# A change to a kernel

A Trainium2 kernel in Tile. Each change is traced through the code before it is run; then its result is given, and at the end why.

## The inputs

From the reference program:

~~~python
D_MODEL = 2048
BATCH = 1
SEQ = 256
DEPTH = 1
GRID_W = 64
CTX_LEN = 256
EPS = 1e-6
ATT_HEADS = 16
ATT_KV_HEADS = 4
ATT_GROUP = ATT_HEADS // ATT_KV_HEADS
ATT_HEAD_DIM = 128
ATT_WIDTH = ATT_HEADS * ATT_HEAD_DIM
ATT_KV_WIDTH = ATT_KV_HEADS * ATT_HEAD_DIM
WINDOW = 128
Q_BLOCK = 128
ROPE_BASE = 10000.0
HG_HEADS = 16
HG_EXPAND = 128
HG_HEAD_V = 128
HG_FDIM = HG_HEADS * HG_EXPAND
HG_VDIM = HG_HEADS * HG_HEAD_V
CHUNK = 64
LB_REST_INIT = 1.5
N_BRANCH = 2
OFF_ATT_Q = 0
OFF_ATT_K = OFF_ATT_Q + ATT_WIDTH
OFF_ATT_V = OFF_ATT_K + ATT_KV_WIDTH
OFF_ATT_G = OFF_ATT_V + ATT_KV_WIDTH
OFF_HG_Q = OFF_ATT_G + ATT_WIDTH
OFF_HG_FF = OFF_HG_Q + HG_FDIM
OFF_HG_FB = OFF_HG_FF + HG_FDIM
OFF_HG_I = OFF_HG_FB + HG_FDIM
OFF_HG_G = OFF_HG_I + HG_VDIM
OFF_MERGE = OFF_HG_G + HG_VDIM
IN_COLS = OFF_MERGE + N_BRANCH * D_MODEL
kernel_name = 'hybrid_hgrn2_swa_sink_block'
_drawn_inputs = setup_inputs
def setup_inputs(seed: int = 0) -> dict:
    key = jax.random.key(seed)
    ks = jax.random.split(key, 17)
    f32 = jnp.float32
    nrm = lambda k, shape: jax.random.normal(k, shape, dtype=f32)
    return {
        'x': nrm(ks[0], (BATCH, SEQ, D_MODEL)),
        'c': nrm(ks[1], (BATCH, D_MODEL)),
        'ctx': nrm(ks[2], (BATCH, CTX_LEN, D_MODEL)),
        'c_ctx': nrm(ks[3], (D_MODEL,)),
        'w_ada': nrm(ks[4], (DEPTH, D_MODEL, 3 * D_MODEL)) * (0.5 * D_MODEL ** -0.5),
        'b_ada': nrm(ks[5], (DEPTH, 3 * D_MODEL)) * 0.02,
        'norm_gain': 1.0 + 0.02 * nrm(ks[6], (DEPTH, D_MODEL)),
        'w_in': nrm(ks[7], (DEPTH, D_MODEL, IN_COLS)) * D_MODEL ** -0.5,
        'b_merge': nrm(ks[8], (DEPTH, N_BRANCH, D_MODEL)) * 0.02,
        'lb_logits_fwd': (0.1 * nrm(ks[9], (DEPTH + 1, HG_FDIM))).at[-1].add(LB_REST_INIT),
        'lb_logits_bwd': (0.1 * nrm(ks[10], (DEPTH + 1, HG_FDIM))).at[-1].add(LB_REST_INIT),
        'hgrn_norm_gain': 1.0 + 0.02 * nrm(ks[11], (DEPTH, HG_VDIM)),
        'w_o_hgrn': nrm(ks[12], (DEPTH, HG_VDIM, D_MODEL)) * HG_VDIM ** -0.5,
        'sink_logits': nrm(ks[13], (DEPTH, ATT_HEADS)) * 0.5,
        'w_o_attn': nrm(ks[14], (DEPTH, ATT_WIDTH, D_MODEL)) * ATT_WIDTH ** -0.5,
        'w_out': nrm(ks[15], (DEPTH, D_MODEL, D_MODEL)) * D_MODEL ** -0.5,
        'final_norm_gain': 1.0 + 0.02 * nrm(ks[16], (D_MODEL,)),
    }
def setup_inputs(seed=0):
    import zlib
    import numpy as np
    out = dict(_drawn_inputs(seed))
    spreads = {}
    factors = {'ctx': 6.502,
     'c_ctx': 3.121,
     'b_ada': 5.965,
     'norm_gain': 8.0,
     'b_merge': 21.596,
     'lb_logits_fwd': 2.936,
     'lb_logits_bwd': 2.984,
     'hgrn_norm_gain': 39.943,
     'sink_logits': 8.0,
     'final_norm_gain': 8.418}
    for name, (base, spread) in spreads.items():
        noise = np.random.default_rng([zlib.crc32(name.encode()), seed]).standard_normal(out[name].shape)
        drawn = base * np.exp(spread * noise) if base else spread * noise
        out[name] = jnp.asarray(drawn.astype(out[name].dtype))
    for name, factor in factors.items():
        out[name] = (out[name] * factor).astype(out[name].dtype)
    return out
~~~

## The kernel

This version passes the check below. Parts that the changes do not touch are left out, as marked.

~~~python
from contextlib import ExitStack
import concourse.bass as bass
import concourse.tile as tile
from concourse import mybir
from concourse._compat import with_exitstack
F32 = mybir.dt.float32
F32R = mybir.dt.float32r
U8 = mybir.dt.uint8
AF = mybir.ActivationFunctionType
ALU = mybir.AluOpType
PSUM = bass.MemoryType.PSUM
P = 128
D = 2048
T = 256
KT = D // P
HD = 128
EPS = 1e-6
NEG = -3.0e38
PRIO = 100000
C_Q, C_K, C_V, C_G = 0, 2048, 2560, 3072
C_HQ, C_FF, C_FB, C_HI, C_HG = 5120, 7168, 9216, 11264, 13312
C_MA, C_MB = 15360, 17408
# ... lines 23 to 29 left out
def block_kernel(ctx: ExitStack, tc: tile.TileContext, x, c, cx, c_ctx, w_ada, b_ada, norm_gain, w_in,
                 b_merge, lb_f, lb_b, hg_gain, w_oh, sink, w_oa, w_out, fin_gain, cst, msk, out):
    nc = tc.nc
    pe, act, dve, pool = nc.tensor, nc.scalar, nc.vector, nc.gpsimd
    def pl(name, bufs=1, **kw):
        return tc.tile_pool(name=name, bufs=bufs, **kw)
    few = ctx.enter_context(pl("few", side="right"))
    fp = ctx.enter_context(pl("fp", side="right"))
    pad = ctx.enter_context(pl("pad"))
    base = ctx.enter_context(pl("base"))
    wp = ctx.enter_context(pl("wp"))
    pj = ctx.enter_context(pl("pj", 4, space=PSUM))
    ps = ctx.enter_context(pl("ps", 1, space=PSUM))
    dram = ctx.enter_context(pl("dram", space=bass.MemoryType.DRAM))
    def row_bcast(src, n):
        return bass.AP(src.tensor, src.offset, [[0, P], [1, n]])
    def wload(w, row0, nk, col0, ncol, rp=None):
        raw = (rp or wp).tile([P, 1024], F32, tag="raw", name="raw", bufs=8 if rp else 5)
        rv = raw[:, : len(col0) * nk * ncol].rearrange("p (g k c) -> p g k c", g=len(col0), k=nk)
# ... lines 49 to 55 stand in the diff
        h = wp.tile([P, 1024], F32R, tag="wh", name="wh", bufs=3)
# ... lines 57 to 63 stand in the diff
        return parts if isinstance(col0, tuple) else parts[0]
    def mm3(o, s, m, first, last):
        pe.matmul(o, s[0], m[0], start=first, stop=False)
        pe.matmul(o, s[0], m[1], start=False, stop=False)
        pe.matmul(o, s[1], m[0], start=False, stop=last)
# ... lines 69 to 76 left out
    def proj_tok_g(w, col0, src, toks):
        banks = [bank() for _ in toks]
        for k0 in range(0, KT, 2):
            h, lo = wchunk(w, k0 * P, 2, col0, 512)
            mm_high_first([(banks[i], src(k0 + j, t), (h[:, j, :], lo[:, j, :]), k0 + j == 0, k0 + j == KT - 1)
                           for j in range(2) for i, t in enumerate(toks)])
            yield len(toks) * 6 * 512
        return banks
    def result(g):
        while True:
            try:
                next(g)
            except StopIteration as e:
                return e.value
    def proj_tok(*a):
        return result(proj_tok_g(*a))
# ... lines 93 to 106 left out
    def proj_col_x_g(w, col0):
        banks = [bank() for _ in range(2)]
        for k0 in range(0, KT, 4):
            h, lo = wchunk(w, k0 * P, 4, col0, 256)
            parts = [(banks[i], slice(i * P, (i + 1) * P), j) for j in range(4) for i in range(2)]
            for o, cs_, j in parts:
                pe.matmul(o.rearrange("p (a t) -> p a t", a=2), h[:, j, cs_], xHL[:, :, k0 + j, :T],
                          start=k0 + j == 0, stop=False)
            for o, cs_, j in parts:
                pe.matmul(o[:, :T], lo[:, j, cs_], xH[:, k0 + j, :T], start=False, stop=k0 + j == KT - 1)
            yield 24 * T
        return banks
    def halves_sum(bank_, tag, bufs):
        o = base.tile([P, 512], F32, tag=tag, name="hsum", bufs=bufs)
        act.activation(o[:, :T], bank_[:, T:], AF.Copy)
# ... lines 122 to 130 left out
    xHL = base.tile([P, 2, KT, 512], F32R, tag="xHL", name="xHL")
# ... lines 132 to 142 left out
    def x_st(kt, t):
# ... lines 144 to 151 left out
    def gate_end(acc, g):
# ... lines 153 to 156 left out
        dve.tensor_reduce(red, tq.rearrange("p (q k) -> p q k", q=4), mybir.AxisListType.X, ALU.add)
        gv = gcol[:, 4 * g: 4 * g + 4]
        dve.tensor_tensor(gv, red, gv, op=ALU.add)
    def forget(banks, d, h0, F):
        for i in range(2):
            sg = base.tile([P, 512], F32, tag="sm", name="sg", bufs=3)
            act.activation(sg, banks[i], AF.Sigmoid)
            dve.tensor_scalar(F[:, i, :], sg, lbc[:, 2 + d, h0 + i: h0 + i + 1],
# ... lines 165 to 169 left out
    F_dr = [[dram.tile([P, 1024], F32, name=f"F{d}_{n}") for n in range(8)] for d in range(2)]
    v_dr = [[dram.tile([P, 1024], F32, name=f"v{g}_{t}") for t in range(2)] for g in range(4)]
    hg_dr = [dram.tile([P, 1024], F32, name=f"hg{g}") for g in range(4)]
    ma_dr = [dram.tile([P, 1024], F32, name=f"ma{n}") for n in range(4)]
    mb_dr = [dram.tile([P, 1024], F32, name=f"mb{n}") for n in range(4)]
    kv_dr = [[dram.tile([P, 1024], F32, name=f"kv{i}_{t}") for t in range(2)] for i in range(2)]
    qr_dr = [dram.tile([P, 1024], F32, name=f"qr{j}") for j in range(4)]
    q_dr = [[dram.tile([P, 1024], F32, name=f"q{j}_{z}") for z in range(2)] for j in range(4)]
    ag_dr = [dram.tile([P, 1024], F32, name=f"ag{j}") for j in range(4)]
    FIRST = (("F0", 2), ("F1", 1), ("F0", 2))
    with pl("st", reuse_waits="tile") as st:
        acc0 = fp.tile([P, 2, 512], F32, tag="acc", name="acc0")
        cT = acc0[:, 1, :].rearrange("p (k r) -> p k r", r=32)
        mod = st.tile([P, 2, KT, 2], F32, name="mod")
        rows = st.tile([48, P], F32, name="rows")
# ... lines 185 to 190 left out
        X = st.tile([P, 4, D], F32, name="X")
        rv = lambda a: a.rearrange("(r p) -> r p", p=P)
        with tc.high_priority(3 * PRIO):
            for i in range(4):
                nc.sync.dma_start(X[:, i, :], (x if i < 2 else cx)[(i % 2) * P: (i % 2 + 1) * P, :])
# ... lines 196 to 199 left out
            act.activation(csig, crow[:32], AF.Sigmoid)
# ... lines 201 to 207 left out
        nc.gpsimd.dma_start(rows[0:32, :], b_ada[0:4096].rearrange("(r p) -> r p", p=P))
        nc.gpsimd.dma_start(rows[32:48, :], rv(norm_gain))
        tp = ps.tile([P, 512], F32, tag="tp", name="tp")
        pe.transpose(tp[:, :48], rows, ident[:48, :48])
        dve.tensor_copy(cols[:, :48], tp[:, :48])
        dve.tensor_scalar(cols[:, 16:32], cols[:, 16:32], 1.0, None, op0=ALU.add)
        dgx = base.tile([P, 512], F32, tag="bb", name="dgx", bufs=2)
        ones = base.tile([P, 512], F32, tag="bb", name="onesx", bufs=2)[:, :P]
        pool.memset(ones, 1.0)
        rsb = acc0[:, 0, :]
        def turn_x(i):
            for n in range(4):
                junk = base.tile([P, 512], F32, tag="sm", name="junk", bufs=3)
                h = X[:, i, n * 512: (n + 1) * 512]
# ... lines 222 to 226 left out
            with tc.high_priority(PRIO):
                dve.tensor_reduce(ssx[:, i: i + 1], ssy[:, i, :], mybir.AxisListType.X, ALU.add)
                rstd_of(ssx[:, i: i + 1], D, rsx[:, i: i + 1])
                dve.tensor_scalar(dgx[:, i * P: (i + 1) * P], ident, rsx[:, i: i + 1], None, op0=ALU.mult)
            for n in range(4):
                blk = X[:, i, n * 512: (n + 1) * 512]
# ... lines 233 to 235 left out
                if n % 2:
                    act.activation(blk, tk, AF.Copy)
                else:
                    dve.tensor_copy(blk, tk)
        def spread_rs():
            pr_ = ps.tile([P, 512], F32, tag="al2", name="prs")
            pe.matmul(pr_, ones, dgx, start=True, stop=True)
            with tc.high_priority(2 * PRIO):
                act.activation(rsb, pr_, AF.Copy)
        def modulation(k, n):
            w = n * P
            pa = ps.tile([P, 512], F32, tag="al1", name="pa")
            for k0 in range(0, KT, 4):
                rv_ = st.tile([P, 2, 4, 256], F32, tag="raw", name="raw", bufs=4)[:, :, :, :w]
# ... lines 250 to 256 left out
            part = base.tile([P, 512], F32, tag="bb", name="part", bufs=2)
            with tc.high_priority(2 * PRIO):
                e = w if k == 0 else 2 * w
                act.activation(part[:, :e], pa[:, :e], AF.Copy)
# ... lines 261 to 267 left out
            with tc.high_priority(2 * PRIO):
                dve.tensor_reduce(red[:, : 2 * n], tq[:, : 2 * w].rearrange("p (q g r) -> p q r g", q=2 * n, g=4)
                                  [:, :, 0:2, :], mybir.AxisListType.X, ALU.add)
# ... lines 271 to 278 left out
        def modulate(kt, between=None, behind=None):
            xm = base.tile([P, 512], F32, tag="sm", name="xm", bufs=3)
            with tc.high_priority(2 * PRIO):
                for i, m in enumerate(halves(xm)):
                    xv_ = X[:, 2 * i: 2 * i + 2, kt * P: (kt + 1) * P]
# ... lines 284 to 311 left out
        def first_loads(u, k, n):
            raws[u] = [wload(w_in, k * P, n, (co,), nc_)[0][:, : n * nc_] for co, nc_ in ((C_FF, 512), (C_FB, 256))]
        def first_highs(u, n):
            tg, nb = FIRST[u % 3]
            f = [wp.tile([P, 1024], F32R, tag=tg_, name=tg_, bufs=3)[:, : n * 512] for tg_ in ("wh", "wl")]
            qt = fp.tile([P, 2, 512], F32R, tag=tg, name="wq", bufs=nb)
            q = [qt[:, r, : n * 256] for r in range(2)]
            for hl, raw in zip((f, q), raws[u]):
                act.activation(hl[0], raw, AF.Copy)
# ... lines 321 to 323 left out
            return [lambda hl=hl, raw=raw: dve.tensor_tensor(hl[1], raw, hl[0].bitcast(F32), op=ALU.subtract)
                    for hl, raw in zip((f, q), raws[u])]
        def first_pieces(first, u, k, n):
            for kt in range(k, k + n):
                last = kt == KT - 1
                parts = [[], [], []]
                for b in range(3):
                    h, lo = chunks[u][b]
                    for i in range(2):
                        cs_ = slice(i * P, (i + 1) * P)
                        parts[b].append((first[b][i], h[:, kt - k, cs_], lo[:, kt - k, cs_]))
# ... lines 335 to 353 left out
        def take(g, n):
            for _ in range(n):
                next(g, None)
# ... lines 357 to 368 left out
        with tc.manual_schedule(engines={mybir.EngineType.PE, mybir.EngineType.SP, mybir.EngineType.Activation,
# ... lines 370 to 384 left out
            for u, (k, n) in enumerate(UNITS):
# ... lines 386 to 394 left out
                for i, _ in enumerate(first_pieces(first, u, k, n)):
# ... lines 396 to 398 left out
        with tc.manual_schedule(engines={mybir.EngineType.PE, mybir.EngineType.SP}):
            for b, (d, h0) in enumerate(((0, 0), (1, 0), (0, 2))):
                tg, nb = FIRST[b]
                ff = fp.tile([P, 2, 512], F32, tag=tg, name="ff", bufs=nb)
                with tc.high_priority(2 * PRIO):
# ... lines 404 to 406 left out
        mkf = wp.tile([P, 1024], F32, tag="raw", name="mkf", bufs=5)[:, : 32 * len(LEVELS)]
# ... lines 408 to 414 left out
    def half(a, h):
        return a.rearrange("p (a h t) -> p a h t", a=2, h=2)[:, :, h, :]
    def pairs_of(a):
        return a.rearrange("p (a t) -> p a t", a=2)
# ... lines 419 to 431 stand in the diff
        fetch(0, 0)
        yield
        for g in range(4):
            for k0 in range(KT):
                gate_chunk(accT[:, 0, :], g, k0)
                if (g, k0) != (3, KT - 1):
                    fetch(g + (k0 + 1) // KT, (k0 + 1) % KT)
# ... lines 439 to 443 left out
        grow_ = base.tile([P, 512], F32, tag="sm", name="grow", bufs=3)
        act.activation(grow_[:KT, :P], tg[:KT, :P], AF.Copy)
        nc.gpsimd.dma_start(gate_rows, grow_[:KT, :P])
    with pl("sp", reuse_waits="tile") as sp:
        S = sp.tile([P, 2, 4, 8, T], F32R, name="S")
        t_at = [0]
        def tmp():
            t_at[0] ^= 1
            return sp.tile([P, 1024], F32, tag="T", name="T") if t_at[0] else \
                fp.tile([P, 1024], F32, tag="acc", name="T")
        def token_sums(g):
            def a(h, kh):
                return [X[:, 8 * kh + 4 * g: 8 * kh + 4 * g + 4, :].rearrange("p k (a h t) -> p k a h t", a=2, h=2)
                        [:, :, :, h, :].bitcast(F32) for X in (xH, xL)]
            def v(t):
                return t.rearrange("p (k a t) -> p k a t", k=4, a=2)
            def put(i, t):
                ks = slice(4 * g, 4 * g + 4)
                dst = [S[:, z, i, ks, :].rearrange("p k t -> p (k t)") for z in range(2)]
                act.activation(dst[0], t, AF.Copy)
                dve.tensor_tensor(dst[1], t, dst[0].bitcast(F32), op=ALU.subtract)
            def step(out, x_, y_, op):
                dve.tensor_tensor(out, x_, y_, op=op)
            a11, a12, a21, a22 = a(0, 0), a(0, 1), a(1, 0), a(1, 1)
            p, q = tmp(), tmp()
            step(v(p), a21[0], a22[0], ALU.add)
            step(v(q), a21[1], a22[1], ALU.add)
            step(p, p, q, ALU.add)
            put(0, p)
            step(v(q), v(p), a11[0], ALU.subtract)
            step(v(q), v(q), a11[1], ALU.subtract)
            put(1, q)
            for i, b in ((3, a12), (2, a22)):
                step(v(p), b[0], v(q), ALU.subtract)
                step(v(p), v(p), b[1], ALU.add)
                put(i, p)
# ... lines 480 to 485 left out
        def combos(b):
            def sub(o, x_, y_):
                with tc.high_priority(PRIO):
# ... lines 489 to 501 left out
        def two(src):
            h = wp.tile([P, 1024], F32R, tag="wh", name="wh", bufs=3)
            lo = wp.tile([P, 1024], F32R, tag="wl", name="wl", bufs=3)
            with tc.high_priority(PRIO):
                act.activation(h, src, AF.Copy)
                dve.tensor_tensor(lo, src, h.bitcast(F32), op=ALU.subtract)
            return h, lo
        def quad_col(d, h0):
            co = (C_FF, C_FB)[d] + h0 * HD
            b = {n: wload(w_in, 1024 * (n[0] == "2"), 8, (co + HD * (n[1] == "2"),), HD)[0]
# ... lines 512 to 514 left out
            sg = [base.tile([P, 512], F32, tag="sm", name="sg", bufs=3) for _ in range(2)]
            s15 = fp.tile([P, 2, 512], F32, tag="F1", name="s15")
            su = None
            def joined(m, s, dst):
                dve.tensor_tensor(s, m, s, op=ALU.add)
                dve.tensor_tensor(dst, pairs_of(s[:, :T]), pairs_of(s[:, T:]), op=ALU.add)
            for (i, _, mv), src in zip(ORDER, combos(b)):
# ... lines 522 to 529 left out
                with tc.high_priority(2 * PRIO):
                    if i < 2:
                        act.activation(s15[:, i, :], m_[i], AF.Copy)
                    elif i == 2:
                        su = base.tile([P, 512], F32, tag="bb", name="su", bufs=2)
                        act.activation(su, m_[0], AF.Copy)
                    elif i == 3:
                        joined(m_[1], su, half(sg[1], 0))
                    elif i == 4:
                        joined(m_[0], s15[:, 1, :], half(sg[1], 1))
                    elif i == 5:
                        joined(m_[2], s15[:, 0, :], half(sg[0], 0))
                    else:
                        act.activation(half(sg[0], 1), pairs_of(m_[0][:, T:]), AF.Copy)
                        dve.tensor_tensor(half(sg[0], 1), pairs_of(m_[0][:, :T]), half(sg[0], 1), op=ALU.add)
            F = fp.tile([P, 2, 512], F32, tag="F0", name="F0", bufs=2)
            for i in (1, 0):
                act.activation(sg[i], sg[i], AF.Sigmoid)
                act.activation(F[:, i, :], sg[i], AF.Identity, scale=lbc[:, 2 + d, h0 + i: h0 + i + 1],
                               bias=lbc[:, d, h0 + i: h0 + i + 1])
            nc.scalar.dma_start(F_dr[d][h0 // 2], F.rearrange("p i t -> p (i t)"))
        def quad_tok(col0, dst):
            m_ = [None] * 7
            out = [fp.tile([P, 2, 512], F32, tag="F0", name="vo", bufs=2) for _ in range(2)]
# ... lines 554 to 556 left out
            def done_with(i):
                def place(t, c):
                    return out[t][:, :, c * T: (c + 1) * T]
                with tc.high_priority(2 * PRIO):
                    if i < 2:
                        sn[i] = base.tile([P, 512], F32, tag="sm", name="sn", bufs=3)
                        act.activation(sn[i], m_[i], AF.Copy)
                    elif i == 2:
                        sn[2] = base.tile([P, 512], F32, tag="bb", name="sn", bufs=2)
                        add(sn[2], m_[2], sn[0])
                    elif i == 3:
                        sn[3] = base.tile([P, 512], F32, tag="bb", name="sn", bufs=2)
# ... lines 569 to 577 left out
            for s in range(2):
                b = {n: wload(w_in, 1024 * (n[0] == "2") + 512 * s, 4, (col0 + T * (n[1] == "2"),), T)[0]
# ... lines 580 to 592 left out
                        o = m_[i][:, z * T: (z + 1) * T]
                        pe.matmul(o, st_(4 * s + k)[:, 0, z, :], lo[:, k, :], start=False,
                                  stop=s == 1 and k == 3 and z == 1, skip_group_check=True)
                    if s == 1:
                        done_with(i)
# ... lines 598 to 614 stand in the diff
            for n in range(1, 8):
# ... lines 616 to 627 stand in the diff
    zero = few.tile([P, 1], F32, name="zero")
    pool.memset(zero, 0.0)
    zeros = zero.to_broadcast([P, T])
    def ctx_decay(F, ds):
        rev = lambda a: bass.AP(a.tensor, a.offset + T - 2, [list(a.ap[0]), [-1, T - 1]])
        for d in ds:
            e = base.tile([P, 512], F32, tag="sm", name="e", bufs=3).rearrange("p (h t) -> p h t", h=2)
            for i in range(2):
                if d == 0:
                    pool.memset(e[:, i, T - 1: T], 1.0)
                    dve.tensor_tensor_scan(rev(e[:, i, 0: T - 1]), rev(F[0][:, i, T + 1: 512]), zeros[:, : T - 1], 1.0,
                                           ALU.mult, ALU.add)
                else:
                    pool.memset(e[:, i, 0:1], 1.0)
                    dve.tensor_tensor_scan(e[:, i, 1:T], F[1][:, i, T: 511], zeros[:, : T - 1], 1.0, ALU.mult, ALU.add)
            dve.scalar_tensor_tensor(F[d][:, :, T:], F[d][:, :, T:], -1.0, e, op0=ALU.add, op1=ALU.mult)
    def pair(g, p, F, banks_q):
# ... lines 645 to 648 left out
        E = [F[d][:, :, T:] for d in range(2)]
# ... lines 650 to 654 left out
        for d in range(2):
            act.activation(v3(A[:, 3 * d, :]), F[d][:, :, 0:T], AF.Identity, scale=-1.0, bias=1.0)
        for i in range(2):
            qs = halves_sum(banks_q[i], "sm", 3)
            qi = qT[:, i * T: (i + 1) * T]
            act.activation(qi, qs, AF.Sigmoid)
            dve.tensor_tensor(qi, qi, qs, op=ALU.mult)
        dve.tensor_tensor(v3(A[:, 2, :]), v3(qT), F[0][:, :, 0:T], op=ALU.mult)
        dve.tensor_tensor(v3(A[:, 1, :]), v3(qT), F[1][:, :, 0:T], op=ALU.mult)
# ... lines 664 to 669 left out
        fc = [F[d][:, :, T:] for d in range(2)]
        kslot = {1: Kmt[:, 0], 2: Kmt[:, 1], 4: fc[0], 8: Kmt[:, 0], 16: qk[:, 0], 32: F[0][:, :, :T], 64: accT[:, 1]}
        qslot = {1: fc[1], 2: accT[:, 1], 8: Kmt[:, 1], 16: qk[:, 1], 32: fc[0]}
        def copies(b):
            for slots, a in ((kslot, 0), (qslot, 1)):
                if b in slots:
                    dst, src = slots[b], mix(a, 3 - 2 * a, 0, 512, b)
                    if len(dst.shape) == 3:
                        for h in range(2):
                            act.activation(dst[:, h].rearrange("p (n two b) -> p n two b", two=2, b=b),
                                           mix(a, 3 - 2 * a, h * T, T, b), AF.Copy)
                    else:
                        act.activation(dst.rearrange("p (n two b) -> p n two b", two=2, b=b), src, AF.Copy)
        def cut(slot, t0, n):
            return slot[:, t0 // T, t0 % T: t0 % T + n] if len(slot.shape) == 3 else slot[:, t0: t0 + n]
        def level(al, c0, b):
            n = 64 if b == 64 else 32
            for a in range(4):
                for g in range(4):
                    s0 = a * P + 32 * g
                    t0 = a * P + (32 * (g ^ 1) if b == 32 else 64 * (1 - g // 2) if b == 64 else 32 * g)
                    o = al[32 * g: 32 * g + 32, c0 + a * n: c0 + a * n + n]
# ... lines 692 to 700 left out
        def keep(al, c0, b):
            if b == 64:
                for c in range(2):
                    hf = slice(64 * c, 64 * c + 64)
                    act.activation(AT[hf, 0:4, 64 * (1 - c): 64 * (2 - c)],
                                   al[hf, c0: c0 + 256].rearrange("p (a b) -> p a b", a=4), AF.Copy)
                return
            src = al[:, c0: c0 + P].rearrange("p (a b) -> p a b", a=4)
            if b in (0, 32):
                act.activation(near[:, :, b: b + 32], src, AF.Copy)
# ... lines 711 to 713 left out
        def spread():
            for g in range(4):
                rows = slice(32 * g, 32 * g + 32)
                for z in range(2):
                    c0 = 32 * (g ^ z)
                    act.activation(AT[rows, 0:4, c0: c0 + 32], near[rows, :, 32 * z: 32 * z + 32], AF.Copy)
        tots = {}
        def grow(b):
            n2 = 512 // (2 * b)
            if b == 1:
                even = [F[d][:, :, 0:T].rearrange("p h (n two) -> p h n two", two=2)[:, :, :, 0] for d in range(2)]
                odd = [F[d][:, :, 0:T].rearrange("p h (n two) -> p h n two", two=2)[:, :, :, 1] for d in range(2)]
# ... lines 726 to 747 left out
        wT = X2[:, 1024:].rearrange("p (a s) -> p a s", a=8)
        for d in range(2):
            tw = ps.tile([P, 512], F32, tag=alt(), name="tw")
            for i in range(2):
                for s in range(2):
# ... lines 753 to 759 stand in the diff
        yield 0.5
        so = hp.tile([P, 2, 512], F32, tag="so", name="so")
        qslot[64] = so[:, 1]
        S = so[:, 0, :].rearrange("p (d h v) -> p d h v", d=2, h=2)
# ... lines 764 to 768 left out
                    pe.matmul(o, wT[:, 4 * d + 2 * i + s, :], vc[:, s, i * HD: (i + 1) * HD],
                              start=s == 0, stop=s == 1)
        act.activation(so[:, 0, :], sb, AF.Copy, scale=-1.0)
        grow(1)
# ... lines 773 to 779 stand in the diff
        for b in (4, 8, 16, 32):
            grow(b)
            copies(2 * b)
# ... lines 783 to 789 stand in the diff
        kt = ps.tile([P, 512], F32, tag="o", name="kt")
        for d in range(2):
            for i in range(2):
                pe.transpose(kt[:, (2 * d + i) * P: (2 * d + i + 1) * P], A[:, 3 * d, i * T + d * P: i * T + (d + 1) * P],
                             ident)
        KT = Kmt[:, 0, :]
        act.activation(KT, kt, AF.Copy)
# ... lines 797 to 803 stand in the diff
            for i in range(2):
                c0 = (2 * d + i) * HD
                pe.matmul(own[:, c0: c0 + HD], KT[:, c0: c0 + HD], v[:, d, i * HD: (i + 1) * HD],
                          start=True, stop=True)
        for d in range(2):
            for i in range(2):
# ... lines 810 to 816 stand in the diff
            for i in range(2):
                o = ob[:, t, i, :]
                hv = slice(i * HD, (i + 1) * HD)
                ht = slice(i * T + t * P, i * T + (t + 1) * P)
# ... lines 821 to 835 left out
        def turned():
# ... lines 837 to 840 left out
            for i in range(2):
# ... lines 842 to 844 left out
                act.activation(bH[:, h, :], tv, AF.Copy, scale=gc)
# ... lines 846 to 849 left out
    def weave(g, filler):
        ahead = step = 0
        while True:
            with tc.high_priority(2 * PRIO if 2 <= step < 6 else PRIO // 2):
                want = next(g, None)
            step += 1
            if want is None:
                break
            ahead -= want * STEP
            while ahead < 0:
                got = next(filler, None)
                if got is None:
                    break
                ahead += got
        run(filler)
    def load_values(g, p):
        cl = slice(p * T, (p + 1) * T)
        for z in (1, 0):
# ... lines 868 to 881 stand in the diff
        tmp = base.tile([P, 4, 2, 2, 32], F32, tag="bb", name="rt", bufs=2)
        sv = src.rearrange("p (h a s d) -> p h a s d", h=4, a=2, s=2)
        sn = cs[:, K_SIN + t * HD: K_SIN + (t + 1) * HD].rearrange("p (a s d) -> p a s d", a=2, s=2)
        for s in range(2):
            dve.tensor_tensor(tmp[:, :, :, s, :], sv[:, :, :, 1 - s, :],
                              sn[:, :, s, :].unsqueeze(1).to_broadcast([P, 4, 2, 32]), op=ALU.mult)
        tf = tmp.rearrange("p (r h) a s d -> p r h (a s d)", r=2)
        dve.tensor_tensor(dst, dst, tf, op=ALU.add)
    XH, XL = xH[:, :, T:], xL[:, :, T:]
    def split(dh, dl, src, **kw):
        act.activation(dh, src, AF.Copy, **kw)
# ... lines 893 to 901 stand in the diff
            pe.transpose(tk[:, j * P: (j + 1) * P], src[:, j * HD: (j + 1) * HD], ident)
        tk = tk.rearrange("p (r c) -> p r c", r=dst[0].shape[1])
        act.activation(dst[0], tk, AF.Copy, scale=scale)
        dve.scalar_tensor_tensor(dst[1], tk, scale, dst[0].bitcast(F32), op0=ALU.mult, op1=ALU.subtract)
    def attn_keys(z, t):
# ... lines 907 to 923 stand in the diff
            qr = base.tile([P, 512], F32, tag="sm", name="qr", bufs=3)
            nc.gpsimd.dma_start(qr, qr_dr[j][:, t * 512: (t + 1) * 512])
            def then():
                q = [XL[:, 8 + 4 * z + 2 * t: 10 + 4 * z + 2 * t, :] for z in range(2)]
                turn_tile(qr, q, HD ** -0.5)
                for z in range(2):
                    nc.gpsimd.dma_start(q_dr[j][z][:, t * 512: (t + 1) * 512].rearrange("p (r c) -> p r c", r=2),
                                        q[z].bitcast(F32))
            return then
        bq = yield from proj_tok_g(w_in, C_Q + 512 * j, x_st, range(2))
# ... lines 934 to 951 stand in the diff
            F[d] = fp.tile([P, 2, 512], F32, tag=f"F{d}", name=f"F{d}", bufs=2 - d)
# ... lines 953 to 976 stand in the diff
        for i in range(SIDE[n]):
            if i in (7, 10, 13, 16):
                tasks_on()
            got = next(side, None)
            if got is None:
                break
            units += got
            if at and units >= at[0] * STEP:
                at.pop(0)
                next(steps, None)
            yield got
        if n < 7:
            F = result(steps)
            res[:] = [F, (yield from proj_col_x_g(w_in, C_HQ + 2 * (n + 1) * HD))]
        else:
            run(side)
    def with_gates(filler):
        for got in filler:
            count[0] += got
            if count[0] >= 1.25 * STEP:
                count[0] -= 1.25 * STEP
                with tc.issue_after(last_lo[0]):
                    next(gate, None)
            yield got
    y = [None] * 4
    with tc.manual_schedule(engines={mybir.EngineType.PE}):
        accT = fp.tile([P, 2, 512], F32, tag="acc", name="acc")
# ... lines 1004 to 1007 left out
        with tc.high_priority(2 * PRIO):
            res = [result(load_forgets(0)), None]
        res[1] = result(proj_col_x_g(w_in, C_HQ))
# ... lines 1011 to 1021 left out
    def part_a(n):
        by = yield from proj_tok_g(w_oh, n * 512, b_st, range(2))
        merged.extend((n, t, by[t]) for t in range(2))
    run(gate)
    def k_mov(j):
        return XH[:, 2 * j: 2 * j + 2, :], XL[:, 2 * j: 2 * j + 2, :]
    def v_st(kt, j):
        r, co = 8 + 2 * kt + j // 2, (j % 2) * HD
        return XH[:, r, co: co + HD], XL[:, r, co: co + HD]
    sgb = {}
    Q_TAGS = (("v", "qk"), ("gate", "so"))
    G_TAGS = ((hp, "Km"), (fp, "acc"))
# ... lines 1034 to 1037 left out
    with tc.manual_schedule(engines={mybir.EngineType.PE}):
        sk = few.tile([P, 16], F32, name="sk")
        pool.tensor_copy(sk[:, 0:1], gcol[:, 0:1])
        nc.gpsimd.dma_start(sk, row_bcast(sink, 16))
# ... lines 1042 to 1045 left out
        def load_gates(j, st):
            st["g"] = gt_tile(j, [P, 4, T], "ga")
            nc.gpsimd.dma_start(st["g"].rearrange("p h t -> p (h t)"), ag_dr[j])
        def attend(sts):
            prs, pTs = {}, {}
            def scores(n):
# ... lines 1052 to 1054 left out
                mm3(sc.rearrange("p (a k) -> p a k", a=2), [X[:, t, i, :] for X in sts[j]["q"]], k_mov(j), True, True)
# ... lines 1056 to 1059 left out
                dve.tensor_reduce(mx[:, 0:1], sc, mybir.AxisListType.X, ALU.max)
                dve.tensor_scalar(mx[:, 1:2], mx[:, 0:1], sk[:, h: h + 1], -1.0, op0=ALU.max, op1=ALU.mult)
                tg, nb = ("bb", 2) if n % 4 == 3 else ("sm", 3)
                pr = base.tile([P, 512], F32, tag=tg, name="pr", bufs=nb)
# ... lines 1064 to 1067 left out
                act.activation(pr, pr, AF.Copy, scale=mx[:, 2:3])
                prs[n] = pr
            def turned(n):
# ... lines 1071 to 1077 left out
                split(pT[0][:, :, i, :], pT[1][:, :, i, :], tk)
            def values(m):
# ... lines 1080 to 1082 left out
                for kt in range(4):
                    mm3(ob, v_st(kt, j), [X[:, kt].rearrange("p h t -> p (h t)") for X in pT], kt == 0, kt == 3)
                br = base.tile([P, 4, P], F32, tag="bb", name="br", bufs=2)
# ... lines 1086 to 1088 left out
                split(xH[:, hs, t * P: (t + 1) * P], xL[:, hs, t * P: (t + 1) * P], br)
            for n in range(36):
# ... lines 1091 to 1096 left out
                if n < 32:
                    with tc.high_priority(2 * PRIO):
                        scores(n)
                yield
                with tc.high_priority(2 * PRIO):
                    if n % 4 == 3 and n > 3:
                        values(n // 4 - 1)
# ... lines 1104 to 1106 left out
        def fill():
            for n in range(4):
                for k, _ in enumerate(part_a(n)):
# ... lines 1110 to 1112 left out
            while merged:
                merge()
                yield
        def merge():
            n, t, b = merged.pop(0)
            with tc.issue_after(last_lo[0]):
# ... lines 1119 to 1123 left out
        def load_y(n):
            y[n] = hp.tile([P, 2, 512], F32, tag="qk", name="y") if n == 3 else \
                fp.tile([P, 2, 512], F32, tag="F0" if n < 2 else "F1", name="y", bufs=2 if n < 2 else 1)
            nc.gpsimd.dma_start(y[n].rearrange("p t c -> p (t c)"), ma_dr[n])
# ... lines 1128 to 1130 left out
        for i, _ in enumerate(attend(sts)):
            if i % 2 == 0:
                next(filler, None)
        run(filler)
# ... lines 1135 to 1137 left out
    for t in range(2):
        nc.sync.dma_start(xv[t], x[t * P: (t + 1) * P, :])
        if t == 0:
            nc.sync.dma_start(fg[0], row_bcast(fin_gain[:1024], 1024))
        nc.gpsimd.dma_start(gt[t], row_bcast(gate_rows[8 * t: 8 * t + 8, :], 1024))
    def part_b(n):
        by = proj_tok(w_oa, n * 512, x_st, range(2))
        for t in range(2):
            yt = base.tile([P, 512], F32, tag="sm", name="yt", bufs=3)
# ... lines 1147 to 1153 left out
        for t in range(2):
            ks = slice(4 * n, 4 * n + 4)
            split(XH[:, ks, t * P: (t + 1) * P], XL[:, ks, t * P: (t + 1) * P], tks[t])
    def load_merge(n):
        sgb[n] = gt_tile(n, [P, 2, 512], "sgb")
        nc.gpsimd.dma_start(sgb[n].rearrange("p t c -> p (t c)"), mb_dr[n])
# ... lines 1160 to 1164 left out
    def y_st(kt, t):
        sl = slice(t * P, (t + 1) * P)
        return XH[:, kt, sl], XL[:, kt, sl]
# ... lines 1168 to 1170 left out
    def settle(t, bo, c0, width, slot):
        cl = slice(c0, c0 + width)
        ch = slice(c0 % 1024, c0 % 1024 + width)
        ht = base.tile([P, 512], F32, tag="bb", name="ht", bufs=2)[:, :width]
        dve.tensor_tensor(ht, bo, gt[c0 // 1024][:, ch], op=ALU.mult)
        dve.tensor_tensor(xv[t][:, cl], xv[t][:, cl], ht, op=ALU.add)
        sq = base.tile([P, 512], F32, tag="sm", name="fsq", bufs=3)[:, :width]
        act.activation(sq, xv[t][:, cl], AF.Square, accum_out=ssf[:, t, slot: slot + 1])
        dve.tensor_tensor(xv[t][:, cl], xv[t][:, cl], fg[c0 // 1024][:, ch], op=ALU.mult)
    lw = [fp.tile([P, 4, 256], F32, tag=tg, name="lw", bufs=nb) for tg, nb in FIRST] + \
        [fp.tile([P, 4, 256], F32, tag="acc", name="lw")]
    fg[1] = at.tile([P, 1024], F32, tag="qk", name="fg")
    nc.gpsimd.dma_start(fg[1], row_bcast(fin_gain[1024:], 1024))
# ... lines 1184 to 1186 left out
    def last_weights(i):
        ks = slice(4 * i, 4 * i + 4)
        dve.tensor_tensor(lw[i], lw[i], gt[1][:, 768:].unsqueeze(1).to_broadcast([P, 4, 256]), op=ALU.mult)
        split(bH[:, ks, :], bL[:, ks, :], lw[i])
# ... lines 1191 to 1206 left out
    for t in range(2):
        settle(t, bo[t][:, :256], D - 512, 256, 3)
        tot = fin[:, 12 + t: 13 + t]
        dve.tensor_reduce(tot, ssf[:, t, 0:4], mybir.AxisListType.X, ALU.add)
        dve.tensor_scalar(tot, tot, 1.0 / D, EPS, op0=ALU.mult, op1=ALU.add)
    for t in range(2):
# ... lines 1213 to 1216 left out
        with tc.high_priority(PRIO):
# ... lines 1218 to 1220 left out
            sq = base.tile([P, 512], F32, tag="sm", name="fsq", bufs=3)[:, :256]
# ... lines 1222 to 1224 left out
        for c0, c1, on_act in ((0, 512, True), (512, 1024, False), (1024, 1536, True), (1536, D, False)):
            o_ = xv[t][:, c0: c1]
            if on_act:
                act.activation(o_, o_, AF.Copy, scale=rs)
            else:
                e = min(c1, D - 256)
                dve.tensor_scalar(xv[t][:, c0: e], xv[t][:, c0: e], rs, None, op0=ALU.mult)
# ... lines 1232 to 1234 left out
            (nc.scalar if on_act else nc.sync).dma_start(out[t * P: (t + 1) * P, c0: c1], o_)
def _constants():
# ... lines 1237 to 1240 left out
    row, col = (tok // 64).astype(np.float32), (tok % 64).astype(np.float32)
# ... lines 1242 to 1255 left out
def kernel(**inputs):
# ... lines 1257 to 1261 left out
    ins = {
# ... lines 1263 to 1271 left out
    for name, v in ins.items():
        v = np.ascontiguousarray(v)
        arrays[f"in_{name}_dram"] = v
        args.append(nc.dram_tensor(f"in_{name}_dram", v.shape, mybir.dt.from_np(v.dtype), kind="ExternalInput").ap())
    args.append(nc.dram_tensor("out_0_dram", (T, D), F32, kind="ExternalOutput").ap())
# ... lines 1277 to 1280 left out
~~~

## The check

Each version is built for the chip and then run in the instruction-level simulator with its race detector on. The run must end, and the outputs must be finite and agree with the reference within bounds. A version can fail by a data race, a semaphore race, a deadlock, NaN or inf, wrong values, a read of memory that it has not written, or a refusal by the build. The simulator fills memory that was never written with NaN and refuses most reads of bytes that still belong to an earlier tile. Tile gives a tile its slot at its first write; tiles of one tag take their slots in the order in which the code first writes them, while other ready work may be reordered; a deadlock over slots is found when the kernel is built.

## Change 1, to the kernel above

~~~diff
--- before.py
+++ after.py
@@ -49,7 +49,12 @@
         for g, co in enumerate(col0):
             nc.sync.dma_start(rv[:, g], w[row0: row0 + nk * P, co: co + ncol].rearrange("(k p) c -> p k c", p=P))
         return raw, rv
-    last_lo = [None]
+    last_hi, last_lo = [None], [None]
+    def behind_chunk():
+        both = ExitStack()
+        both.enter_context(tc.issue_after(last_hi[0]))
+        both.enter_context(tc.issue_after(last_lo[0]))
+        return both
     def wchunk(w, row0, nk, col0, ncol):
         cl = col0 if isinstance(col0, tuple) else (col0,)
         raw, rv = wload(w, row0, nk, cl, ncol)
@@ -57,7 +62,7 @@
         lo = wp.tile([P, 1024], F32R, tag="wl", name="wl", bufs=3)
         n = len(cl) * nk * ncol
         with tc.high_priority(PRIO):
-            act.activation(h[:, :n], raw[:, :n], AF.Copy)
+            last_hi[0] = act.activation(h[:, :n], raw[:, :n], AF.Copy).ins
             last_lo[0] = dve.tensor_tensor(lo[:, :n], raw[:, :n], h[:, :n].bitcast(F32), op=ALU.subtract).ins
         parts = [(h[:, g * nk * ncol: (g + 1) * nk * ncol].rearrange("p (k c) -> p k c", k=nk),
                   lo[:, g * nk * ncol: (g + 1) * nk * ncol].rearrange("p (k c) -> p k c", k=nk)) for g in range(len(cl))]
@@ -419,13 +424,31 @@
     def run(g):
         for _ in g:
             pass
+    outs = []
+    def send():
+        while outs:
+            nc.scalar.dma_start(*outs.pop(0))
     def output_gate(g):
         bg = yield from proj_tok_g(w_in, C_HG + 512 * g, x_st, range(2))
         for t in range(2):
             sg = base.tile([P, 512], F32, tag="sm", name="sgg", bufs=3)
             act.activation(sg, bg[t], AF.Sigmoid)
             dve.tensor_tensor(sg, bg[t], sg, op=ALU.mult)
-            nc.gpsimd.dma_start(hg_dr[g][:, t * 512: (t + 1) * 512], sg)
+            outs.append((hg_dr[g][:, t * 512: (t + 1) * 512], sg))
+    def bias_row(row, n, late=None):
+        bb = base.tile([P, 512], F32, tag="bb", name="bb", bufs=2)
+        if late is not None:
+            pool.tensor_copy(bb[:, 0:1], late)
+        nc.gpsimd.dma_start(bb, row_bcast(b_merge[row: row + 1, n * 512: (n + 1) * 512], 512))
+        return bb
+    def merge_out(row, n):
+        bb = bias_row(row, n)
+        bm = yield from proj_tok_g(w_in, (C_MA, C_MB)[row] + n * 512, x_st, range(2))
+        for t in range(2):
+            sg = base.tile([P, 512], F32, tag="sm", name="sgm", bufs=3)
+            dve.tensor_tensor(sg, bm[t], bb, op=ALU.add)
+            act.activation(sg, sg, AF.Sigmoid)
+            nc.scalar.dma_start((ma_dr, mb_dr)[row][n][:, t * 512: (t + 1) * 512], sg)
     def gates():
         def fetch(g, k0):
             nc.gpsimd.dma_start(wg, w_ada[k0 * P: (k0 + 1) * P, 4096 + 512 * g: 4608 + 512 * g])
@@ -598,17 +621,12 @@
             for t in range(2):
                 nc.gpsimd.dma_start(dst[t], out[t].rearrange("p a c -> p (a c)"))
         with tc.manual_schedule(engines={mybir.EngineType.PE}):
-            bv0 = proj_tok(w_in, C_HI, x_st, range(4))
-            for g in range(2):
-                token_sums(g)
-            for t in range(2):
-                vo = fp.tile([P, 2, 512], F32, tag="F0", name="vo", bufs=2)
-                with tc.high_priority(2 * PRIO):
-                    act.activation(vo[:, 0, :], bv0[t], AF.Copy)
-                    dve.tensor_copy(vo[:, 1, :], bv0[2 + t])
-                nc.gpsimd.dma_start(v_dr[0][t], vo.rearrange("p a c -> p (a c)"))
-            run(output_gate(0))
-            for g in range(1, 4):
+            for n, g in enumerate((output_gate(0), output_gate(1), output_gate(2), merge_out(0, 0))):
+                run(g)
+                send()
+                if n < 2:
+                    token_sums(n)
+            for g in range(4):
                 quad_tok(C_HI + 512 * g, v_dr[g])
             for i, co in enumerate((C_K, C_V)):
                 quad_tok(co, kv_dr[i])
@@ -616,12 +634,6 @@
                 for d in range(2):
                     if (d, n) != (0, 1):
                         quad_col(d, 2 * n)
-    def bias_row(row, n, late=None):
-        bb = base.tile([P, 512], F32, tag="bb", name="bb", bufs=2)
-        if late is not None:
-            pool.tensor_copy(bb[:, 0:1], late)
-        nc.gpsimd.dma_start(bb, row_bcast(b_merge[row: row + 1, n * 512: (n + 1) * 512], 512))
-        return bb
     hp = ctx.enter_context(pl("hg", reuse_waits="tile"))
     bH = hp.tile([P, KT, T], F32R, name="bH")
     bL = hp.tile([P, KT, T], F32R, name="bL")
@@ -753,7 +765,7 @@
                     pe.transpose(tw[:, (2 * i + s) * P: (2 * i + s + 1) * P], E[d][:, i, s * P: (s + 1) * P], ident)
             act.activation(wT[:, 4 * d: 4 * d + 4, :], tw.rearrange("p (a b) -> p a b", a=4), AF.Copy)
         copies(1)
-        yield 2.0
+        yield 1.75
         for f in done:
             f()
         done[:] = []
@@ -773,7 +785,7 @@
         copies(2)
         grow(2)
         copies(4)
-        yield 1.75
+        yield 1.5
         a1 = al_bank()
         for z, b in enumerate((0, 1, 2, 4)):
             level(a1, z * P, b)
@@ -783,7 +795,7 @@
         grow(64)
         for z, b in enumerate((0, 1, 2, 4)):
             keep(a1, z * P, b)
-        yield 4.0
+        yield 3.5
         a3, a4 = al_bank(), al_bank()
         for al, c0, b in ((a3, 0, 8), (a3, P, 16), (a3, 2 * P, 32), (a4, 0, 64)):
             level(al, c0, b)
@@ -797,7 +809,7 @@
         for al, c0, b in ((a3, 0, 8), (a3, P, 16), (a3, 2 * P, 32), (a4, 0, 64)):
             keep(al, c0, b)
         spread()
-        yield 1.25
+        yield 1.0
         S2 = X2[:, 512:1024].rearrange("p (d h v) -> p d h v", d=2, h=2)
         own = al_bank()
         for d in range(2):
@@ -810,7 +822,7 @@
                 c0 = (2 * d + i) * HD
                 dve.scalar_tensor_tensor(S2[:, d, i, :], S[:, d, i, :], tots[128][:, d, 2 * i + d: 2 * i + d + 1],
                                          own[:, c0: c0 + HD], op0=ALU.mult, op1=ALU.add)
-        yield 1.25
+        yield 1.0
         ob = ps.tile([P, 2, 2, HD], F32, tag="o", name="ob")
         for t in range(2):
             tq = slice(t * P, (t + 1) * P)
@@ -868,14 +880,6 @@
             for t in range(2):
                 nc.gpsimd.dma_start(vv[:, z, t, :], v_dr[g][t].rearrange("p (a c) -> p a c", a=2)[:, z, cl])
         nc.gpsimd.dma_start(hg, hg_dr[g].rearrange("p (t c) -> p t c", t=2)[:, :, cl])
-    def merge_out(row, n):
-        bb = bias_row(row, n)
-        bm = yield from proj_tok_g(w_in, (C_MA, C_MB)[row] + n * 512, x_st, range(2))
-        for t in range(2):
-            sg = base.tile([P, 512], F32, tag="sm", name="sgm", bufs=3)
-            dve.tensor_tensor(sg, bm[t], bb, op=ALU.add)
-            act.activation(sg, sg, AF.Sigmoid)
-            nc.scalar.dma_start((ma_dr, mb_dr)[row][n][:, t * 512: (t + 1) * 512], sg)
     def rope(dst, src, t):
         cos = cs[:, K_COS + t * HD: K_COS + (t + 1) * HD].unsqueeze(1).unsqueeze(1).to_broadcast([P, 2, 2, HD])
         dve.tensor_tensor(dst, src.rearrange("p (r h d) -> p r h d", r=2, h=2), cos, op=ALU.mult)
@@ -893,9 +897,7 @@
         dve.tensor_tensor(dl, src, dh.bitcast(F32), op=ALU.subtract)
     tasks, task = [], [None]
     def tasks_on():
-        if task[0]:
-            task[0]()
-        task[0] = tasks.pop(0)() if tasks else None
+        task[0] = (task[0]() if task[0] else None) or (tasks.pop(0)() if tasks else None)
     def turn_tile(src, dst, scale=1.0):
         tk = ps.tile([P, 512], F32, tag="tp", name="tkt")
         for j in range(4):
@@ -907,17 +909,24 @@
         def fetch():
             kr = base.tile([P, 512], F32, tag="sm", name="kr", bufs=3)
             nc.gpsimd.dma_start(kr, kv_dr[0][t][:, z * 512: (z + 1) * 512])
-            if z == 0:
-                kx, kr = kr, base.tile([P, 512], F32, tag="sm", name="kx", bufs=3)
-                rope(kr.rearrange("p (r h d) -> p r h d", r=2, h=2), kx, t)
-            return lambda: turn_tile(kr, [X[:, z: 8: 2, t * P: (t + 1) * P] for X in (XH, XL)])
+            dst = [X[:, z: 8: 2, t * P: (t + 1) * P] for X in (XH, XL)]
+            if z:
+                return lambda: turn_tile(kr, dst)
+            def rotate():
+                kx = base.tile([P, 512], F32, tag="sm", name="kx", bufs=3)
+                with behind_chunk():
+                    rope(kx.rearrange("p (r h d) -> p r h d", r=2, h=2), kr, t)
+                return lambda: turn_tile(kx, dst)
+            return rotate
         return fetch
     def attn_values():
         for t in range(4):
             vr = base.tile([P, 512], F32, tag="sm", name="vr", bufs=3)
             nc.gpsimd.dma_start(vr, kv_dr[1][t % 2][:, (t // 2) * 512: (t // 2 + 1) * 512])
+            yield
             rows = slice(8 + 2 * t, 10 + 2 * t)
-            split(XH[:, rows, :], XL[:, rows, :], vr.rearrange("p (r c) -> p r c", r=2))
+            with behind_chunk():
+                split(XH[:, rows, :], XL[:, rows, :], vr.rearrange("p (r c) -> p r c", r=2))
             yield
     def attn_queries(j):
         def fetch(t):
@@ -934,18 +943,24 @@
         for t in range(2):
             qr = base.tile([P, 512], F32, tag="sm", name="qr", bufs=3)
             rope(qr.rearrange("p (r h d) -> p r h d", r=2, h=2), bq[t], t)
-            nc.gpsimd.dma_start(qr_dr[j][:, t * 512: (t + 1) * 512], qr)
+            outs.append((qr_dr[j][:, t * 512: (t + 1) * 512], qr))
             tasks.append(lambda t=t: fetch(t))
     def attn_gates(j):
         for hf in range(2):
-            bg = yield from proj_col_x_g(w_in, C_G + 512 * j + 256 * hf)
+            cols_ = proj_col_x_g(w_in, C_G + 512 * j + 256 * hf)
+            for k in range(4):
+                yield next(cols_)
+                if k == 0 and outs:
+                    with behind_chunk():
+                        send()
+            bg = result(cols_)
             for i, b in enumerate(bg):
                 gs = halves_sum(b, "bb", 2)
                 sg = base.tile([P, 512], F32, tag="sm", name="sga", bufs=3)[:, :T]
                 act.activation(sg, gs, AF.Sigmoid)
                 dve.tensor_tensor(sg, sg, gs, op=ALU.mult)
                 c0 = (2 * hf + i) * T
-                nc.gpsimd.dma_start(ag_dr[j][:, c0: c0 + T], sg)
+                outs.append((ag_dr[j][:, c0: c0 + T], sg))
     def load_forgets(n):
         F = [None, None]
         for d in range(2):
@@ -953,24 +968,28 @@
             nc.gpsimd.dma_start(F[d].rearrange("p i t -> p (i t)"), F_dr[d][n])
             yield
         for d in range(2):
-            ctx_decay(F, (d,))
+            with behind_chunk() if last_lo[0] else ExitStack():
+                ctx_decay(F, (d,))
             yield
         return F
     def side_work():
-        values = attn_values()
+        values, NB = attn_values(), 16
         tasks.extend(attn_keys(z, t) for z in range(2) for t in range(2))
-        blocks = (output_gate(1), merge_out(0, 0), output_gate(2), attn_queries(0), merge_out(0, 1), output_gate(3),
+        blocks = (attn_queries(0), merge_out(0, 1), output_gate(3),
                   attn_queries(1), merge_out(0, 2), attn_gates(0), merge_out(0, 3), attn_queries(2), merge_out(1, 0),
                   attn_gates(1), merge_out(1, 1), attn_queries(3), merge_out(1, 2), attn_gates(2), merge_out(1, 3),
                   attn_gates(3))
         for n, g in enumerate(blocks):
             for k, got in enumerate(g):
                 yield got
-                if n > 16 and k % 2:
+                if outs and k == 0:
+                    with behind_chunk():
+                        send()
+                if n > NB - 3:
                     next(values, None)
             yield 0
     side = side_work()
-    SIDE = (20, 20, 20, 20, 20, 20, 20, 31)
+    SIDE = (17, 17, 17, 17, 17, 17, 17, 25)
     def inputs(n, res):
         units, F, at = 0, None, [2.5, 5, 6.5, 8]
         steps = load_forgets(n + 1) if n < 7 else iter(())
~~~

### Trace

1. Hunks in order.
- 49: adds `last_hi` and `behind_chunk()` (two `issue_after` blocks).
- 57: records the ACT high-part instruction of each chunk.
- 419: adds `outs`, `send()`; `output_gate` queues its stores instead of issuing them; `bias_row` and `merge_out` move up.
- 598: four projection blocks run before the quads; `quad_tok` now covers g = 0.
- 616: the old `bias_row` is removed.
- 753 to 810: smaller `yield` weights.
- 868: the old `merge_out` is removed.
- 893: `tasks_on` chains the returned callables.
- 907: keys get a `rotate` stage with `kx` in "sm"; `attn_values` yields twice per t.
- 934: the `qr` and `sga` stores go to `outs`; `attn_gates` steps its projection by hand.
- 953: `ctx_decay` runs behind the last chunk; the block list shrinks to 16, with NB = 16 and a new SIDE.

2. `behind_chunk` before any chunk exists: `issue_after(None)` would be a bad call. `load_forgets` guards with `if last_lo[0]`. Other uses come inside `side_work`, after the quad phase has run `wchunk` through `proj_tok_g`. Both names are set in the same `wchunk`, so one being set implies the other.

3. First block loop. n = 0: `run(output_gate(0))` queues two `sgg` tiles, then `send()` empties `outs` before `token_sums(0)`. n = 1 is the same with gate 1, and n = 2 with gate 2 but without `token_sums`. n = 3 is `merge_out(0, 0)`, which issues its own stores to `ma_dr[0]`. `hg_dr[0..2]` and `ma_dr[0]` are therefore written; side work keeps `output_gate(3)` and merges (0,1) to (1,3). `token_sums` takes g = 0 and 1 before any `quad_tok` reads S. `v_dr[0]`, formerly from `bv0`, is now stored by `quad_tok` through `nc.gpsimd.dma_start(dst[t], ...)`.

4. Moved names: `merge_out` calls `bias_row`, now defined beside it, and uses `x_st`, `ma_dr`, `mb_dr`, all defined earlier. Later users of `bias_row` still find it in the same function scope.

5. SIDE count. Blocks: attn_queries(0), merge, output_gate(3), then on to attn_gates(3), 16 in all. `proj_tok_g` yields 16/2 = 8 times; `proj_col_x_g` yields 16/4 = 4 times, twice in `attn_gates`, so 8. With `yield 0` each block gives 9, so 144 in all. SIDE: 7·17 + 25 = 144. Every yield is consumed; the last `run(side)` then ends the generator.

6. `attn_gates` stepping: four `next(cols_)` calls take k = 0..3, all the chunks. `result(cols_)` then meets StopIteration and returns the banks. No chunk is lost.

7. Could deferred stores deadlock the three "sm" slots? Two tiles may be pending while pair steps or tasks ask for more. The store waits for its own data and for the latest chunk's ACT and DVE instructions, all traced before it. Those chunks need "wh" and "wl" slots freed by earlier PE matmuls, whose PE order precedes the pair instructions that would want another "sm" tile; their raw slots are freed by the ACT and DVE instructions of earlier chunks. ACT and DVE are not in that manual schedule. No cycle appears in the printed lines; some pair steps are left out.

8. Key tasks. Call 1 fetches z0 t0, call 2 rotates, call 3 turns (None, so the next task is popped). z1 tasks skip `rotate`. By call 7 all four keys are turned; eight query tasks need about eight more calls. Calls come at i = 7, 10, 13, 16, four per pair. `attn_queries(3)` is block 11 and finishes around side yield 107, in pair 6 (which starts at 102), so its two tasks are done within pair 6.

9. Could values overwrite the rows that queries use as scratch? `attn_values` writes rows 8 to 15 of XH and XL, and `then` uses XL from row 8. Values start when n > 13, at side yield 126, which is i = 7 of pair 7; the query tasks ended in pair 6. Values need 8 `next` calls, and blocks 14 and 15 give 16.

10. Now drain `outs` over the whole side sequence. The old store was `nc.gpsimd.dma_start(ag_dr[j][:, c0: c0 + T], sg)`, issued at once; it is removed. Its replacement is `outs.append(...)`. What calls `send()`? The first loop of step 3; `side_work` at `if outs and k == 0`; and `attn_gates` at `if k == 0 and outs`.
- First trip: `attn_queries(0)` appends two `qr` stores after its last yield; `merge_out(0, 1)` at k = 0 sends them.
- Middle trip: `attn_gates(0)`, hf = 0, appends c0 = 0 and 256; hf = 1 sends these after its first chunk, then appends c0 = 512 and 768; `merge_out(0, 3)` at k = 0 sends those.
- Last trip: `attn_gates(3)` is block 15. hf = 1 sends the hf = 0 pair at k = 0, then appends c0 = 512 and 768 after its fourth chunk. The block ends, `yield 0` runs, and the block loop is over. No block 16 exists to send them.

11. Is there a later flush? `inputs` for n = 7 ends with `run(side)`, which only exhausts the generator. The later code is unchanged by the diff, and `outs` and `send` are names that the diff introduces, so an unchanged line cannot be expected to call this `send`. Both stores remain in the Python list and are never instructions.

12. Consequence: `ag_dr[3]` is a [128, 1024] DRAM tile whose columns 512:1024 have no writer. `load_gates` issues `nc.gpsimd.dma_start(st["g"]..., ag_dr[j])`, the whole tile. For j = 3 it covers heads 2 and 3 of that group, 128 × 512 fp32 values that nobody wrote. No wait can help, because no store exists.

13. Other deferred stores: `hg_dr[3]` and every `qr_dr[j]` have a following block, so each is sent. Only the final pair is lost. Moving the stores to `nc.scalar` is legal: these are plain fp32 SBUF-to-DRAM copies, which the Trainium skill's DMA page allows from the ACT queue.

14. Weighing: slots, task order, yield counts and moved names hold on the printed lines. The missing flush is certain on every schedule, and the attention gate load for j = 3 meets it by reading unwritten DRAM. With NaN fill, the same bytes could instead be reported as NaN, but the earliest event is the unwritten read. The forecast is failure as a read of memory never written, with NaN as the alternative report.

Verdict before the run: it reads memory that it has not written, or goes out of bounds (chance of passing: 4 in 100).

### Result

The version produced NaN or inf.

~~~text
NonfiniteError: qr3_134 has 65536 nan elements, 100%
~~~

## Trying a fix

The message names `qr_dr[3]`; 65536 is 128 x 512, one `fetch(t)` load, wholly NaN. Each of blocks 0 to 11 takes nine side yields, so `attn_queries(3)`, block 11, appends its stores to `outs` and its tasks to `tasks` during yield 108. `merge_out(1, 2)` gives yield 109. Pair 6 starts at 103, so yield 110 is `i` = 7, where `tasks_on()` precedes `next(side)`. The earlier tasks have run out, so the t = 0 load is traced before the resumed `send()`. The line `outs.append((qr_dr[j]...` set this off. A repair has to trace pending stores before the load; `fetch(t)` covers every `j` without moving any count. Steps 10 to 12 found the same deferral losing the last `ag_dr[3]` stores, which need a flush after the blocks.

~~~diff
--- before.py
+++ after.py
@@ -931,4 +931,7 @@
     def attn_queries(j):
         def fetch(t):
+            if outs:
+                with behind_chunk():
+                    send()
             qr = base.tile([P, 512], F32, tag="sm", name="qr", bufs=3)
             nc.gpsimd.dma_start(qr, qr_dr[j][:, t * 512: (t + 1) * 512])
@@ -989,4 +992,6 @@
                     next(values, None)
             yield 0
+        with behind_chunk():
+            send()
     side = side_work()
     SIDE = (17, 17, 17, 17, 17, 17, 17, 25)
~~~

The early send stands where `next(side)` would have issued it, behind the same chunk, so the load of `qr_dr[3]` now has a traced writer to wait for. The final `send()` runs when `run(side)` resumes the generator, before `load_gates` reads `ag_dr[3]`. Yield counts and tiles stay as they were. The new risk is the last pair of "sm" tiles, held until that store, and any fault that the NaN hid; both look small. Chance of passing: 87 in 100.

The patched version passed the check.

The run confirms that both edits together pass; neither was run alone, so the last flush is not proven by itself, and the patched version was not run on a chip. The patch cures the fault and, by the printed counts, adds no excess order: the guard in `fetch(t)` finds pending stores only for j = 3, t = 0, where the resumed block was about to send them. These counts take it that the left-out lines 1011 to 1021 run `inputs` once for each pair, in order from n = 0. No part of the change is given up, and no further place to mend shows.

## Why change 1 failed

The rule that decides the case: a wait can only follow a store that has already been traced, so a deferred store has to be traced before its reload. Before the change `attn_queries` issued each `qr` store at once, ahead of `tasks.append`, which protected every `j`. After it, for j = 1 and 2 no `tasks_on` falls between append and send; for j = 0 the keys are queued ahead. For j = 3 the order is fixed in the code, so a chip would load stale HBM there too (not run).

The trace in hindsight. The failure was reached by a wrong cause. Steps 10 to 12 decided on `ag_dr[3]`, and the run stopped earlier, at `qr3`.

Step 14 is false at "task order": the fetch for j = 3 precedes its store. Its "the earliest event is the unwritten read" is false of `ag_dr[3]`; the `qr3` load in pair 6 comes first. Step 13's "so each is sent" holds, but for j = 3 the send comes after the first load. Step 8 had the needed figures, 107 and 102, and never set them against `send()`.

The missing last flush is a real second fault in the code; the patched version closes it with `send()` after the block loop. Step 7's slot doubt, which rested on left-out lines, is answered already by the failing run: a deadlock over slots is found when the kernel is built, and change 1 was built and ran. Step 7 is also false where it has the store wait for the chunk's DVE instruction: `issue_after` adds an edge only from instructions on the engine of the one it is given, so a store on `nc.scalar` is ordered behind `last_hi[0]` alone; this played no part in the failure. Step 2 is false where it puts the other uses of `behind_chunk` inside `side_work`: the one in `rotate` runs from `tasks_on()` in `inputs`. Its conclusion holds, since chunks exist by then.

To carry over. When a store is deferred to a queue while the task that reloads its data is queued at once, count both on one call index for every block. The rule, from the code and the message: the store must be traced before its reload, for example by a send at the head of the reload, and stores that the last block leaves queued need a flush.
